# Two-layer model with four token-mixing branches and gated convolutional feed-forward

A Trainium2 kernel in Tile, and a series of changes to it. Each change is traced through the code, then its result is given.

Each layer normalises 256 tokens, runs four mixing branches (Fourier, grouped-query attention, an mLSTM and differential attention), merges them, projects, and applies a convolutional gated feed-forward block. `weights` loads fp32 weights into `raw` tiles and splits each into a `F32R` value `hi` and a remainder `lo`, and `mm3` accumulates three matmuls per product in PSUM. `Flow` keeps all TensorE work in program order and steps the branch generators within and between projections, so that their work fills gaps. Tiles share slots by tag in the `work` and `psum` pools, and the framework derives the semaphores from each tile's reads and writes.

## The inputs

The reference program's inputs, by name, type and shape:

~~~text
x: float32 [1, 256, 1024]
norm_mix_g: float32 [2, 1024]
w_in: float32 [2, 1024, 8976]
mlstm_gate_bias: float32 [2, 4, 4]
qk_norm_g: float32 [2, 2, 64]
mlstm_norm_g: float32 [2, 512]
diff_lambda: float32 [2, 4, 64]
diff_norm_g: float32 [2, 128]
rel_bias: float32 [32, 4]
w_branch: float32 [2, 4, 512, 1024]
w_out: float32 [2, 1024, 1024]
norm_ffn_g: float32 [2, 1024]
w_up: float32 [2, 1024, 5632]
conv_w: float32 [2, 3, 2816]
conv_b: float32 [2, 2816]
w_down: float32 [2, 2816, 1024]
final_norm_g: float32 [1024]
~~~

## The kernel

This version passes the check below. Parts that the changes do not touch are left out, as marked.

~~~python
import math
from contextlib import ExitStack
import numpy as np
import concourse.bass as bass
import concourse.tile as tile
from concourse import mybir
from concourse.masks import make_identity
F32 = mybir.dt.float32
F32R = mybir.dt.float32r
I32 = mybir.dt.int32
AF = mybir.ActivationFunctionType
ALU = mybir.AluOpType
AX = mybir.AxisListType
PSUM = bass.MemoryType.PSUM
DRAM = bass.MemoryType.DRAM
P = 128
S = 256
NT = S // P
D = 1024
KD = D // P
DEPTH = 2
BW = 512
HD = 64
DFF = 2816
NF = DFF // P
EPS = 1e-6
NEG = -1.0e30
URGENT = 1000
MIDS = 7
LATENCY = {
# ... lines 31 to 35 left out
EARLY = 2
FIRST_PLACE = 9
PAIR_BY = {0: ("AV", "AV", "AG", "VG"), 1: ("AV", "VG", "VG", "VG")}
LATE_BY = ("VG", "AV", "AV", "VG", "AV", "AV", "AV", "AV")
FIRST_AT = ("ys", "L"), ("vA", "caug"), ("qTb", "hc"), ("ys", "bk"), ("ys", "L"), ("ys", "L"), ("whi", "wlo")
FIRST_BY = (("AV", "AG", "VG", "AV", "AG", "AV", "AV"), ("VV", "AV", "GG", "VV", "AG", "AG", "AG"))
TILE_OPTS = {}
C_A, C_BQ, C_BK = 0, 512, 1024
C_CQ, C_CK, C_CV, C_CO, C_CG = 1280, 1792, 2304, 2816, 3328
C_DQ, C_DK, C_DV, C_GATE = 3344, 3856, 4368, 4880
def flip(ap):
    a = [list(v) for v in ap.ap]
    step, n = a[-1]
    a[-1] = [-step, n]
    return bass.AP(ap.tensor, ap.offset + step * (n - 1), a)
def swap(ap):
    a = [list(v) for v in ap.ap]
    step, n = a[2]
    a[2] = [-step, n]
    return bass.AP(ap.tensor, ap.offset + step * (n - 1), a)
class Flow:
    def __init__(self, nc, tc):
        self.nc, self.tc = nc, tc
        self.clock = 0.0
        self.tasks = []
        self.events = set()
    def mm(self, ps, lhsT, rhs, start, stop):
        passes = 1 if rhs.dtype == F32R else 4
        self.clock += passes * rhs.free_size() / 2400.0 + 0.003
        self.tc.keep_in_program_order(self.nc.tensor.matmul(ps, lhsT, rhs, start=start, stop=stop))
    def tr(self, ps, src, ident):
        self.clock += 0.107
        self.tc.keep_in_program_order(self.nc.tensor.transpose(ps, src, ident))
    def add(self, gen):
        task = [0.0, gen]
        self.tasks.append(task)
        self._step(task)
        return task
    def _step(self, task):
        try:
            v = next(task[1])
        except StopIteration:
            self.tasks.remove(task)
            return
        task[0] = v if isinstance(v, str) else self.clock + v
    def signal(self, name):
        self.events.add(name)
    def tick(self):
        for task in list(self.tasks):
            at = task[0]
            if at in self.events if isinstance(at, str) else self.clock >= at:
                self._step(task)
    def finish(self, task):
        while task in self.tasks:
            assert not isinstance(task[0], str) or task[0] in self.events, task[0]
            self._step(task)
def build(nc, tc, A, out):
    ctx = ExitStack()
    with ctx:
        const = ctx.enter_context(tc.tile_pool(name="const", bufs=1))
        work = ctx.enter_context(tc.tile_pool(name="work", bufs=1))
        psum = ctx.enter_context(tc.tile_pool(name="psum", bufs=4, space=PSUM))
        dram = ctx.enter_context(tc.tile_pool(name="dram", bufs=1, space=DRAM))
        body(nc, tc, A, out, const, work, psum, dram)
def body(nc, tc, A, out, const, work, psum, dram):
    seq = [0]
    flow = Flow(nc, tc)
    mm, tr = flow.mm, flow.tr
    def nm(tag):
        seq[0] += 1
        return f"{tag}_{seq[0]}"
    SLOTS = {"raw": 4, "whi": 3, "wlo": 3, "ys": 6, "L": 5, "gate": 2}
    def big(tag="L", dt=F32):
        cols = 1040 if tag in ("vA", "caug") else 1024
        return work.tile([P, cols], dt, tag=tag, name=nm(tag), bufs=SLOTS.get(tag, 1))
    def mid(dt=F32):
        return work.tile([P, 512], dt, tag="b2", name=nm("b2"), bufs=MIDS)
    def small(cols, dt=F32, tag="sm", bufs=4):
        return work.tile([P, cols], dt, tag=f"{tag}{cols}", name=nm(tag), bufs=bufs)
    def one(rows=P, dt=F32):
        return work.tile([P, S], dt, tag="b1", name=nm("b1"), bufs=8)[:rows]
    def acc():
        return psum.tile([P, 512], F32, tag="mm", name=nm("mm"), bufs=4)
    def scr():
        return psum.tile([P, 512], F32, tag="at", name=nm("at"), bufs=4)
    def load(name, shape, src):
        t = const.tile(list(shape), F32, tag=name, name=name)
        nc.sync.dma_start(t, src)
        return t
    engine = {"V": nc.vector, "G": nc.gpsimd}
    STD, ALT = ("whi", "wlo"), ("ys", "L")
    def weights(srcs, a, b, at=("whi", "wlo"), by="AV"):
        n = a * b
        raw = big("raw")
        hi, lo = (big(tag, F32R) for tag in at)
        r3 = raw[:, :n].rearrange("p (a b) -> p a b", a=a)
        if not isinstance(srcs, list):
            srcs = [(0, srcs)]
        for c0, src in srcs:
            nc.sync.dma_start(r3[:, :, c0 : c0 + src.shape[-1]], src)
        if by[0] == "A":
            nc.scalar.copy(hi[:, :n], raw[:, :n])
        else:
            engine[by[0]].tensor_copy(hi[:, :n], raw[:, :n])
        engine[by[1]].tensor_sub(lo[:, :n], raw[:, :n], hi[:, :n])
        return (
            hi[:, :n].rearrange("p (a b) -> p a b", a=a),
            lo[:, :n].rearrange("p (a b) -> p a b", a=a),
        )
    def rows_of(src):
        return src.rearrange("(k p) c -> p k c", p=P)
    def mm3(ps, lh, ll, rh, rl, first, last):
        mm(ps, lh, rh, first, False)
        mm(ps, lh, rl, False, False)
        mm(ps, ll, rh, False, last)
    def guess(v, cols):
        y = small(cols, tag="ry")
        nc.vector.tensor_scalar(y.bitcast(I32), v.bitcast(I32), -0.5, float(0x5F3759DF - (1 << 31)), ALU.mult, ALU.add)
        return y
    def rsqrt(ss, cols, scale):
        v = small(cols, tag="rv")
        nc.vector.tensor_scalar(v, ss, scale * 2.0 ** 26, EPS * 2.0 ** 26, ALU.mult, ALU.add)
        y = guess(v, cols)
        t = small(cols, tag="rt")
        for three in (3.0, 12.0, 768.0):
            nc.vector.tensor_mul(t, y, v)
            nc.vector.tensor_mul(t, t, y)
            nc.vector.scalar_tensor_tensor(y, t, three, y, ALU.subtract, ALU.mult)
        return y
    def rsqrt_of_two(ss):
        v = small(1, tag="rv")
        nc.vector.tensor_scalar(v, ss[:, 0:1], ss[:, 1:2], EPS * 2.0 ** 26, ALU.add, ALU.add)
        y = guess(v, 1)
        t = small(1, tag="rt")
        for three in (3.0, 12.0, 768.0):
            nc.vector.scalar_tensor_tensor(t, y, v, y, ALU.mult, ALU.mult)
            nc.vector.scalar_tensor_tensor(y, t, three, y, ALU.subtract, ALU.mult)
        return y
    ident = const.tile([P, P], F32, name="ident")
    make_identity(nc, ident)
    x_sb = [const.tile([P, D], F32, tag=f"x{t}", name=f"x{t}") for t in range(NT)]
    pairR = const.tile([P, 64], F32R, name="pairR")
    nc.vector.tensor_add(pairR, ident[:, 0:64], ident[:, 64:P])
    gpad = const.tile([P, NT, 4, 32], F32, name="gpad")
    nc.gpsimd.memset(gpad, 0.0)
    bias = const.tile([P, 4, 3 * P], F32, name="bias")
    def rel_bias():
# ... lines 183 to 187 left out
        ps = scr()
        mm(ps[:4], relb, onehot, True, True)
        tv = mid()[:4]
        nc.vector.tensor_copy(tv, ps[:4])
        rows = dram.tile([4, 512], F32, tag="rows", name="rows")
        nc.sync.dma_start(rows, tv)
        skew = dram.tile([4, P, 513], F32, tag="skew", name="skew")
        nc.sync.dma_start(
            bass.AP(skew.tensor, skew.offset, [[513, P], [P * 513, 4], [1, 512]]),
            bass.AP(rows.tensor, rows.offset, [[0, P], [512, 4], [1, 512]]),
        )
        nc.sync.dma_start(bias, bass.AP(skew.tensor, skew.offset + P - 1, [[512, P], [P * 513, 4], [1, 3 * P]]))
    top, low = slice(0, HD), slice(HD, P)
    def four(t):
        return t.rearrange("p (h s) -> p h s", h=4)
    def split_T(src_ps, hi, lo, scale=None):
        if scale is None:
            nc.scalar.copy(hi, src_ps)
            nc.vector.tensor_sub(lo, src_ps, hi)
        else:
            nc.scalar.activation(hi, src_ps, AF.Copy, scale=scale)
            nc.vector.scalar_tensor_tensor(lo, src_ps, scale, hi, ALU.mult, ALU.subtract)
    def transposed(src, t, hi, lo, scale=None, at=0):
        ps = scr()
        for j in range(4):
            tr(ps[:, j * P : (j + 1) * P], src[:, j * P : (j + 1) * P], ident)
        c = slice(t * P, (t + 1) * P)
        split_T(four(ps), hi[:, at : at + 4, c], lo[:, at : at + 4, c], scale)
    ends = {}
    def normed(t, g, emit, add=None):
        with tc.high_priority(offset=URGENT):
            ss = small(2, tag="ss")
            cs = slice(0, 512), slice(512, 1024)
            xs = [x_sb[t][:, c] for c in cs]
            ys = [mid() for _ in cs]
            for half in range(2):
                if add is not None:
                    nc.vector.tensor_add(xs[half], xs[half], add[half])
                nc.scalar.activation(mid(), xs[half], AF.Square, scale=2.0 ** 13 / math.sqrt(D), accum_out=ss[:, half : half + 1])
                if add is not None and half == 0:
                    nc.gpsimd.tensor_mul(ys[0], xs[0], g[:, cs[0]])
            r = rsqrt_of_two(ss)
            if add is None:
                nc.vector.scalar_tensor_tensor(ys[0], xs[0], r, g[:, cs[0]], ALU.mult, ALU.mult)
            else:
                ends[nc.scalar] = nc.scalar.activation(ys[0], ys[0], AF.Copy, scale=r)
            emit(0, ys[0])
            ends[nc.vector] = nc.vector.scalar_tensor_tensor(ys[1], xs[1], r, g[:, cs[1]], ALU.mult, ALU.mult)
            emit(1, ys[1])
    def normed_T(t, g, pair, add=None):
        halves = []
        normed(t, g, lambda half, xn: halves.append(xn), add)
        def place():
            with tc.high_priority(offset=URGENT):
                for half in range(2):
                    transposed(halves[half], t, *pair, at=4 * half)
        return place
    def wide_T(name):
        return (
            work.tile([P, KD, S], F32R, tag=name + "hi", name=nm(name)),
            work.tile([P, KD, S], F32R, tag=name + "lo", name=nm(name)),
        )
    def gain(src, tag, cols, eng=None):
        g = work.tile([P, cols], F32, tag=tag, name=nm(tag))
        (eng or nc.sync).dma_start(g, src.partition_broadcast(P))
        return g
    def win(layer, c0, width):
        return lambda k, per: rows_of(A["w_in"][layer, k * P : (k + per) * P, c0 : c0 + width])
    def tok_proj(lhs, srcs):
        hi, lo = lhs
        n = hi.shape[1]
        ps = [acc() for _ in range(NT)]
        for k0 in range(0, n, 2):
            wh, wl = weights(srcs(k0, 2), 2, 512)
            for k in (k0, k0 + 1):
                for t in range(NT):
                    c = slice(t * P, (t + 1) * P)
                    mm3(ps[t], hi[:, k, c], lo[:, k, c], wh[:, k - k0], wl[:, k - k0], k == 0, k == n - 1)
            if k0 + 2 < n:
                flow.tick()
        return ps
    def stacked(ps, pair):
        for dst, rows, others in ((pair[0], top, low), (pair[1], low, top)):
            nc.scalar.copy(dst[rows], ps[rows])
            nc.vector.tensor_sub(dst[others], ps[rows], dst[rows])
    def feat_proj(uT, layer, c0, emit):
        hi, lo = uT
        for pair in range(2):
            tiles = [weights(win(layer, c0 + pair * 256, 256)(k, 4), 4, 256) for k in (0, 4)]
            ps = acc()
            for j in range(2):
                for k in range(KD):
                    wh, wl = tiles[k // 4]
                    c = slice(j * P, (j + 1) * P)
                    mm3(ps[:, j * S : (j + 1) * S], wh[:, k % 4, c], wl[:, k % 4, c], hi[:, k, :], lo[:, k, :], k == 0, k == KD - 1)
                if j == 0:
                    flow.tick()
            emit(slice(pair * 2, pair * 2 + 2), ps.rearrange("p (j s) -> p j s", j=2))
            flow.tick()
    def ys_tiles():
        return tuple(big("ys", F32R).rearrange("p (k s) -> p k s", k=4) for _ in range(2))
    def kv_sets(layer):
        sets = []
        for k0, n in ((0, 3), (3, 3), (6, 2)):
            rows = slice(k0 * P, (k0 + n) * P)
            w = weights(
                [
                    (0, rows_of(A["w_in"][layer, rows, C_BK : C_BK + 256])),
                    (256, rows_of(A["w_in"][layer, rows, C_CG : C_CG + 16])),
                ],
                n,
                272,
                FIRST_AT[k0 // 3],
                FIRST_BY[layer][k0 // 3],
            )
            sets += [(w, i) for i in range(n)]
        return sets
    def q_sets(layer):
        return [weights(win(layer, C_BQ, 512)(k, 2), 2, 512, FIRST_AT[3 + k // 2], FIRST_BY[layer][3 + k // 2]) for k in range(0, KD, 2)]
    def first_blocks(uT, sets, qsets, places):
        hi, lo = uT
        kv, q = [acc() for _ in range(NT)], [acc() for _ in range(NT)]
        for t in range(NT):
            if places[t]:
                places[t]()
            c = slice(t * P, (t + 1) * P)
            for k in range(KD):
                (wh, wl), i = sets[k]
                mm3(kv[t][:, :272], hi[:, k, c], lo[:, k, c], wh[:, i], wl[:, i], k == 0, k == KD - 1)
            gv = kv[t][:, 256:272].rearrange("p (g h) -> p g h", g=4)
            nc.vector.tensor_copy(gpad[:, t, 0:2, 0:4], gv[:, 0::2])
            nc.vector.tensor_copy(gpad[:, t, 2:4, 0:4], gv[:, 1::2])
            for k in range(KD):
                wh, wl = qsets[k // 2]
                mm3(q[t], hi[:, k, c], lo[:, k, c], wh[:, k % 2], wl[:, k % 2], k == 0, k == KD - 1)
        return kv, q
    def gqa(ps_kv, ps_q, layer, ys):
        qkg = gain(A["qk_norm_g"][layer].rearrange("a d -> (a d)"), "qkg", 2 * HD)
        gq = big("gq")
        tab = gq[:, :512].rearrange("p (w a t d) -> p w a t d", w=2, a=2, t=NT)
        v_sb = gq[:, 512:768].rearrange("p (t c) -> p t c", t=NT)
        k0 = gq[:, 768:].rearrange("p (t c) -> p t c", t=NT)
        for w in range(2):
            g = qkg[:, w * HD : (w + 1) * HD]
# ... lines 332 to 335 left out
                    nc.vector.tensor_mul(tab[:, w, 1, t, to], rope[:, t, 1, to], g[:, fr])
        ssq = small(20, tag="ssq")
        kr = big("bk")[:, :512].rearrange("p (t j c) -> p t j c", t=NT, j=2)
        def roped(ps, heads, w, t, dst):
            shape = [P, heads, 2, 32]
            p4 = ps.rearrange("p (h a d) -> p h a d", h=heads, a=2)
            cc = tab[:, w, 0, t].rearrange("p (o a d) -> p o a d", o=1, a=2).to_broadcast(shape)
            sn = tab[:, w, 1, t].rearrange("p (o a d) -> p o a d", o=1, a=2).to_broadcast(shape)
            t1 = mid()[:, : heads * HD].rearrange("p (h a d) -> p h a d", h=heads, a=2)
            nc.vector.tensor_mul(t1, p4, cc)
            t2 = mid()[:, : heads * HD].rearrange("p (h a d) -> p h a d", h=heads, a=2)
            nc.vector.tensor_mul(t2, swap(p4), sn)
            nc.gpsimd.tensor_add(dst, t1, t2)
        def squares(ps, cols, heads, o):
            junk = mid()
            nc.scalar.activation(junk[:, :cols], ps, AF.Square)
            nc.vector.tensor_reduce(ssq[:, o : o + heads], junk[:, :cols].rearrange("p (h d) -> p h d", h=heads), AX.X, ALU.add)
        qr = []
        for t in range(NT):
            squares(ps_kv[t][:, :P], P, 2, 16 + 2 * t)
            roped(ps_kv[t][:, :P], 2, 1, t, k0[:, t].rearrange("p (h a d) -> p h a d", h=2, a=2))
            nc.scalar.copy(v_sb[:, t], ps_kv[t][:, P : 2 * P])
            squares(ps_q[t], 512, 8, 8 * t)
            q = mid()
            roped(ps_q[t], 8, 0, t, q.rearrange("p (h a d) -> p h a d", h=8, a=2))
# ... lines 361 to 364 left out
        for t in range(NT):
            r2 = rs[:, 16 + 2 * t : 18 + 2 * t].rearrange("p (h o) -> p h o", o=1).to_broadcast([P, 2, HD])
            for j in range(2):
                nc.vector.tensor_mul(kr[:, t, :, j * HD : (j + 1) * HD], k0[:, t].rearrange("p (h d) -> p h d", h=2), r2)
        yield LATENCY["gqa"][0]
        qs = [big(tag, F32R).rearrange("p (h s) -> p h s", h=4) for tag in ("qTb", "mg0")]
        k2 = big("mg1", F32R).rearrange("p (a j s) -> p a j s", a=2, j=2)
        kh, kl = k2[:, 0], k2[:, 1]
        for t in range(NT):
            ps = scr()
            for j in range(4):
                tr(ps[:, j * P : (j + 1) * P], qr[t][:, j * P : (j + 1) * P], ident)
            stacked(four(ps), [q2[:, :, t * P : (t + 1) * P] for q2 in qs])
        ps = scr().rearrange("p (t j c) -> p j t c", t=NT, j=2)
        for t in range(NT):
            for j in range(2):
                tr(ps[:, j, t], kr[:, t, j], ident)
        nc.scalar.copy(kh.rearrange("p j (t c) -> p j t c", t=NT), ps)
        nc.vector.tensor_sub(kl.rearrange("p j (t c) -> p j t c", t=NT), ps, kh.rearrange("p j (t c) -> p j t c", t=NT))
        yield LATENCY["gqa"][1]
        def scores(t, g):
            ps = [scr() for _ in range(2)]
            for i in range(2):
                for par in range(2):
                    q2 = qs[par][:, 2 * g + i, t * P : (t + 1) * P]
                    mm(ps[par][:, i * S : (i + 1) * S], q2, kh[:, g], True, False)
                    mm(ps[par][:, i * S : (i + 1) * S], q2, kl[:, g], False, True)
            pes = []
            for par in range(2):
                h0 = 4 * g + par
                mx = small(2, tag="mx")
                nc.vector.tensor_reduce(mx, ps[par].rearrange("p (j s) -> p j s", j=2), AX.X, ALU.max)
                nmx = small(2, tag="nmx")
                nc.vector.scalar_tensor_tensor(nmx, mx, -1.0, rs8[:, 8 * t + h0 : 8 * t + h0 + 3 : 2], ALU.mult, ALU.mult)
                pe = mid()
                sums = small(2, tag="bsum")
                for i in range(2):
                    h = h0 + 2 * i
                    nc.scalar.activation(pe[:, i * S : (i + 1) * S], ps[par][:, i * S : (i + 1) * S], AF.Exp, bias=nmx[:, i : i + 1], scale=rs8[:, 8 * t + h : 8 * t + h + 1], accum_out=sums[:, i : i + 1])
                nc.vector.reciprocal(sums, sums)
                for i in range(2):
# ... lines 406 to 408 left out
        def flips(pes):
            pTs = []
            for pe in pes:
                ps = scr()
                for j in range(4):
                    tr(ps[:, j * P : (j + 1) * P], pe[:, j * P : (j + 1) * P], ident)
                pT = mid()
                nc.scalar.copy(pT, ps)
                pTs.append(pT)
            return pTs
        def values(t, g, pTs):
            av = scr()[:, :S].rearrange("p (i q) -> p i q", i=2)
            for par in range(2):
                pT = pTs[par].rearrange("p (i st q) -> p st i q", i=2, st=NT)
                for st in range(NT):
                    mm(av[(top, low)[par]], v_sb[:, st, g * HD : (g + 1) * HD], pT[:, st], st == 0, st == NT - 1)
            hs, c = slice(2 * g, 2 * g + 2), slice(t * P, (t + 1) * P)
            split_T(av, ys[0][:, hs, c], ys[1][:, hs, c])
# ... lines 427 to 438 left out
    def fourier(a, ys):
        H = P + 1
        for c in range(0, 4, 2):
            z_ps = scr()
            for j in range(2):
                for t in range(NT):
                    mm(z_ps[:, j * S : (j + 1) * S], a[t][:, (c + j) * P : (c + j + 1) * P], dft[:, t], t == 0, t == NT - 1)
            z = mid()
            nc.scalar.copy(z, z_ps)
            yield LATENCY["fourier"][0]
            w_ps = scr()
            for j in range(2):
                o = j * S
                mm(w_ps[:, o : o + H], bd[:, 0], z[:, o : o + H], True, True)
                mm(w_ps[:, o + H : o + S], bd[:, 1], z[:, o + H : o + S], True, True)
            uv = mid().rearrange("p (j s) -> p j s", j=2)
            nc.scalar.copy(uv, w_ps.rearrange("p (j s) -> p j s", j=2))
            y = mid().rearrange("p (j s) -> p j s", j=2)
            nc.gpsimd.tensor_sub(y[:, :, 1:P], uv[:, :, 1:P], uv[:, :, H:S])
            nc.vector.tensor_add(flip(y[:, :, H:S]), uv[:, :, 1:P], uv[:, :, H:S])
            nc.vector.tensor_copy(y[:, :, 0 : H : P], uv[:, :, 0 : H : P])
            nc.scalar.copy(ys[0][:, c : c + 2, :], y)
            nc.vector.tensor_sub(ys[1][:, c : c + 2, :], y, ys[0][:, c : c + 2, :])
    def mlstm(layer, got, ys):
        gb = work.tile([P, 1], F32, tag="gb", name=nm("gb"))
        nc.vector.memset(gb, 0.0)
        for g, d in ((0, 0), (2, 1), (1, 2), (3, 3)):
            nc.sync.dma_start(gb[32 * d : 32 * d + 4, :], A["mlstm_gate_bias"][layer, g].rearrange("(h o) -> h o", o=1))
        yield LATENCY["mlstm"][0]
        ps_g = scr()
        for t in range(NT):
            tr(ps_g[:, t * P : (t + 1) * P], gpad[:, t].rearrange("p g c -> p (g c)"), ident)
        R = 64
# ... lines 472 to 483 left out
        RT = work.tile([P, S], F32, tag="rowT", name=nm("rowT"))
        aR = RT[0:R]
        nc.vector.tensor_sub(aR, ig, bc)
        M = one(R)
        m1 = work.tile([R, 1], F32, tag="m1", name=nm("m1"))
# ... lines 489 to 502 left out
        MM = one(dt=F32R)
# ... lines 504 to 514 left out
        acol = work.tile([P, NT, 64], F32, tag="acol", name=nm("acol"))
        ecol = work.tile([P, NT, P], F32, tag="ecol", name=nm("ecol"))
# ... lines 517 to 520 left out
        ktok = got["ck"]
        kT = big().rearrange("p (h s) -> p h s", h=4)
        for t in range(NT):
            ps = scr()
# ... lines 525 to 530 left out
        sc = float(P) ** -0.5
        caug = big("caug").rearrange("p (h c) -> p h c", h=8)
        kws = []
        for d in range(2):
# ... lines 535 to 541 left out
        for d in range(2):
            for hp in range(2):
                ps = scr().rearrange("p (j c) -> p j c", j=2)
                for j in range(2):
                    h = 2 * hp + j
                    mm(ps[:, j, 0:130], kws[d][:, h * P : (h + 1) * P], vA[:, d, h, :], True, True)
                nc.scalar.copy(caug[:, d * 4 + 2 * hp : d * 4 + 2 * hp + 2, :], ps[:, :, 0:130])
            yield LATENCY["mlstm"][5]
        yield f"cq{layer}"
        qT = got["cq"]
        yield LATENCY["mlstm"][6]
        hc = big("hc")
        hcs = [hc[:, t * 512 : (t + 1) * 512] for t in range(NT)]
        qkss = {}
        def dots(c):
            cs = slice(c * P, (c + 1) * P)
            qk = scr()
            for h in range(4):
                mm(qk[:, h * P : (h + 1) * P], kT[:, h, cs], qT[:, h, cs], True, True)
            qkss[c] = mid()
            nc.scalar.activation(qkss[c], qk, AF.Copy, scale=sc)
        def decays(d):
            ws = [mid() for _ in range(NT)]
            for hp in range(2):
                ep = scr().rearrange("p (j s) -> p j s", j=2)
                for j in range(2):
                    r = d * 32 + 2 * hp + j
                    mm(ep[:, j], pairR[:, r : r + 1].to_broadcast([P, P]), MM, True, True)
                for c in range(NT):
                    for j in range(2):
                        h = 2 * hp + j
                        r = d * 32 + h
                        o = slice(h * P, (h + 1) * P)
                        nc.vector.scalar_tensor_tensor(ws[c][:, o], ep[:, j, c * P : (c + 1) * P], acol[:, c, r : r + 1], cmask[:, d], ALU.add, ALU.add)
            for c in range(NT):
                nc.scalar.activation(ws[c], ws[c], AF.Exp)
                nc.gpsimd.tensor_mul(ws[c], qkss[c], ws[c])
            return ws
        def outputs(c, d, st):
            cs = slice(c * P, (c + 1) * P)
            num = work.tile([P, 4, 130], F32, tag="num", name=nm("num"), bufs=2)
            for hp in range(2):
                ps = scr().rearrange("p (j c) -> p j c", j=2)
                for j in range(2):
                    h = 2 * hp + j
                    mm(ps[:, j, 0:130], st[:, h * P : (h + 1) * P], vA[:, c, h, :], True, True)
                nc.scalar.copy(num[:, 2 * hp : 2 * hp + 2, :], ps[:, :, 0:130])
                if c != d:
                    ps = scr().rearrange("p (j c) -> p j c", j=2)
                    for j in range(2):
                        h = 2 * hp + j
                        mm(ps[:, j, 0:130], qT[:, h, cs], caug[:, d * 4 + h, :], True, True)
                    for j in range(2):
                        h = 2 * hp + j
                        r = d * 32 + h
                        nc.vector.scalar_tensor_tensor(num[:, h, :], ps[:, j, 0:130], ecol[:, c, r : r + 1], num[:, h, :], ALU.mult, ALU.add)
            den = small(4, tag="den")
            d3 = den.rearrange("p (h o) -> p h o", o=1)
            nc.vector.scalar_tensor_tensor(d3, num[:, :, P : P + 1], -1.0, num[:, :, P : P + 1], ALU.mult, ALU.max)
            nc.vector.tensor_max(den, den, ecol[:, c, 64 + d * 32 : 64 + d * 32 + 4])
            rec = small(4, tag="drec")
            nc.vector.reciprocal(rec, den)
            for h in range(4):
                dst = hcs[c][:, h * P : (h + 1) * P]
                if d == 0:
                    nc.vector.tensor_scalar(dst, num[:, h, 0:P], rec[:, h : h + 1], None, ALU.mult)
                else:
                    nc.vector.scalar_tensor_tensor(dst, num[:, h, 0:P], rec[:, h : h + 1], dst, ALU.mult, ALU.add)
        def finish(t):
            og = got["co"][t]
            sq = mid()
            nc.scalar.activation(sq, hcs[t], AF.Square)
            ss = small(4, tag="css")
            nc.vector.tensor_reduce(ss, four(sq), AX.X, ALU.add)
            r = rsqrt(ss, 4, 1.0 / P)
            for h in range(4):
                c = slice(h * P, (h + 1) * P)
                nc.vector.scalar_tensor_tensor(og[:, c], hcs[t][:, c], r[:, h : h + 1], og[:, c], ALU.mult, ALU.mult)
        dots(0)
        dots(1)
        ws = decays(0)
        yield LATENCY["mlstm"][7]
        outputs(0, 0, ws[0])
        yield LATENCY["mlstm"][8]
        outputs(1, 0, ws[1])
        ws = decays(1)
        yield LATENCY["mlstm"][9]
        outputs(0, 1, ws[0])
        yield f"co{layer}"
        finish(0)
        yield LATENCY["mlstm"][10]
        outputs(1, 1, ws[1])
        finish(1)
        yield LATENCY["mlstm"][11]
# ... lines 636 to 682 left out
        def flips(s):
            ps = scr()
            for jh in range(2):
                for st in range(NT):
                    j = jh * 2 + st
                    tr(ps[:, j * P : (j + 1) * P], s[:, jh, st * P : (st + 1) * P], ident)
            wT = mid()
            nc.scalar.copy(wT, ps)
            return wT
# ... lines 692 to 745 left out
        def step(t, half, k, w):
            h, l = mT[k // 4]
            c = slice(t * P, (t + 1) * P)
            mm3(ps[t][half], h[:, k % 4, c], l[:, k % 4, c], w[0][:, k % 2], w[1][:, k % 2], k == 0, k == KD - 1)
        def tile_of(kh, half, at):
            return weights(rows_of(A["w_out"][layer, kh * P : (kh + 2) * P, half * 512 : (half + 1) * 512]), 2, 512, at, LATE_BY[kh + half])
# ... lines 752 to 777 left out
    LAG, HOLD = 4, 16
    def ffn(layer, vT, places):
        cv_raw = work.tile([88, P], F32, tag="cvr", name=nm("cvr"))
        nc.sync.dma_start(cv_raw[0:66], A["conv_w"][layer].rearrange("j (c p) -> (j c) p", p=P))
        nc.sync.dma_start(cv_raw[66:88], A["conv_b"][layer].rearrange("(c p) -> c p", p=P))
        cv = work.tile([P, 88], F32, tag="cv", name=nm("cv"))
# ... lines 784 to 789 left out
        def up_tiles(pair):
            res = []
            for part in range(2):
                c0 = part * DFF + pair * 2 * P
                res.append([])
                for i in range(2):
                    rows = slice(i * 4 * P, (i + 1) * 4 * P)
                    at = places_of.get(pair, ([ALT, ALT, X1, X2], [STD, STD, STD, ALT])[pair % 2])[2 * part + i]
                    res[-1].append(weights(rows_of(A["w_up"][layer, rows, c0 : c0 + 2 * P]), 4, 2 * P, at, PAIR_BY.get(pair, ('AV',) * 4)[2 * part + i]))
            return res
        def down_tile(f):
            at = last_downs.get(f, (X3, ALT)[f % 2])
            return weights(A["w_down"][layer, f * P : (f + 1) * P, :].rearrange("p (a c) -> p a c", a=2), 2, 512, at)
        def up(ps, tiles, j):
            fc = slice(j * P, (j + 1) * P)
            for k in range(KD):
                wh, wl = tiles[k // 4]
                mm3(ps, wh[:, k % 4, fc], wl[:, k % 4, fc], vT[0][:, k, :], vT[1][:, k, :], k == 0, k == KD - 1)
        def hidden(f, a, lin, pair_h):
            cvt = one()
            nc.scalar.activation(cvt, a, AF.Identity, bias=cv[:, 66 + f : 67 + f], scale=cv[:, NF + f : NF + f + 1])
            nc.vector.scalar_tensor_tensor(cvt[:, 1:S], a[:, 0 : S - 1], cv[:, f : f + 1], cvt[:, 1:S], ALU.mult, ALU.add)
            nc.vector.scalar_tensor_tensor(cvt[:, 0 : S - 1], a[:, 1:S], cv[:, 2 * NF + f : 2 * NF + f + 1], cvt[:, 0 : S - 1], ALU.mult, ALU.add)
            nc.scalar.activation(cvt, cvt, AF.Gelu_apprx_tanh)
            nc.vector.tensor_mul(cvt, cvt, lin)
            hh, hl = pair_h[:, f % 2, 0], pair_h[:, f % 2, 1]
            nc.scalar.copy(hh, cvt)
            (nc.vector if f >= NF - 3 else nc.gpsimd).tensor_sub(hl, cvt, hh)
            return hh, hl
        d_ps = []
        hs, dn = {}, {}
        def down(f, t, halves=(0, 1)):
            if not d_ps:
                d_ps.extend([acc() for _ in range(2)] for _ in range(NT))
            c = slice(t * P, (t + 1) * P)
            h, w = hs[f], dn[f]
            for half in halves:
                mm3(d_ps[t][half], h[0][:, c], h[1][:, c], w[0][:, half], w[1][:, half], f == 0, f == NF - 1)
        def first_pair(pair_h):
            tiles = up_tiles(0)
            outs = []
            for t in range(NT):
                if places[t]:
                    places[t]()
                c = slice(t * P, (t + 1) * P)
                ps = acc()
                for part in range(2):
                    for k in range(KD):
                        wh, wl = tiles[part][k // 4]
                        mm3(ps[:, part * S : (part + 1) * S], vT[0][:, k, c], vT[1][:, k, c], wh[:, k % 4], wl[:, k % 4], k == 0, k == KD - 1)
                o = mid()
                nc.scalar.copy(o, ps)
                outs.append(o)
            ps = [scr().rearrange("p (a s) -> p a s", a=2) for _ in range(2)]
            for t in range(NT):
                for j in range(2):
                    for part in range(2):
                        c = slice(part * S + j * P, part * S + (j + 1) * P)
                        tr(ps[j][:, part, t * P : (t + 1) * P], outs[t][:, c], ident)
                if t == 0:
                    yield
            for j in range(2):
                hs[j] = hidden(j, ps[j][:, 0], ps[j][:, 1], pair_h)
        for f in range(NF):
            if f % 2 == 0:
                tag = ("gate", "mg0", "mg1", "gate")[f // 2 % 4]
                pair_h = big(tag, F32R).rearrange("p (j a s) -> p j a s", j=2, a=2)
                if f == 0:
                    begun = first_pair(pair_h)
                    next(begun)
                elif f == 2:
                    with tc.issue_after(ends[nc.vector].ins), tc.issue_after(ends[nc.scalar].ins):
                        tiles = up_tiles(1)
                else:
                    tiles = up_tiles(f // 2)
            if f < 2:
                continue
            ps = scr().rearrange("p (a s) -> p a s", a=2)
            for part in range(2):
                up(ps[:, part], tiles[part], f % 2)
                if f == 2 and part == 0:
                    for _ in begun:
                        pass
# ... lines 873 to 890 left out
    def load_x(t):
        for half in range(2):
            c = slice(half * 512, (half + 1) * 512)
            nc.sync.dma_start(x_sb[t][:, c], A["x"][0, t * P : (t + 1) * P, c])
# ... lines 895 to 901 left out
    for layer in range(DEPTH):
# ... lines 903 to 918 left out
        flow.tick()
        ps = tok_proj(uT, win(layer, C_CK, 512))
        got["ck"] = big().rearrange("p (t c) -> p t c", t=NT)
        for t in range(NT):
            nc.scalar.copy(got["ck"][:, t], ps[t])
        flow.signal(f"ck{layer}")
        flow.tick()
        ps = tok_proj(uT, win(layer, C_CV, 512))
        got["cv"] = big("vA").rearrange("p (t h c) -> p t h c", t=NT, h=4)
        nc.gpsimd.memset(got["cv"][:, :, :, P : P + 2], 1.0)
        for t in range(NT):
            nc.scalar.copy(got["cv"][:, t, :, 0:P], four(ps[t]))
        flow.signal(f"cv{layer}")
        flow.tick()
        got["cq"] = big().rearrange("p (h s) -> p h s", h=4)
        feat_proj(uT, layer, C_CQ, lambda hs, ps: nc.scalar.copy(got["cq"][:, hs], ps))
        flow.signal(f"cq{layer}")
        flow.tick()
        ps = tok_proj(uT, win(layer, C_A, 512))
        a = [mid() for _ in range(NT)]
        for t in range(NT):
# ... lines 940 to 943 left out
        flow.finish(t_b)
        dq = [big(tag, F32R).rearrange("p (h s) -> p h s", h=4) for tag in ("qTb", "gq")]
        feat_proj(uT, layer, C_DQ, lambda hs, ps: stacked(ps, [q2[:, hs] for q2 in dq]))
        gC = gain(A["mlstm_norm_g"][layer], "gC", 512)
        ps = tok_proj(uT, win(layer, C_CO, 512))
        got["co"] = []
        for t in range(NT):
            og = mid()
            nc.scalar.activation(og, ps[t], AF.Tanh, scale=0.5)
            nc.vector.scalar_tensor_tensor(og, og, 1.0, gC, ALU.add, ALU.mult)
            got["co"].append(og)
        flow.signal(f"co{layer}")
        flow.tick()
        dk = [big(tag, F32R).rearrange("p (h s) -> p h s", h=4) for tag in ("L", "bk", "dx", "gate")]
        def keys(hs, ps):
            for k2, l2, rows, others in ((dk[0], dk[2], top, low), (dk[1], dk[3], low, top)):
                nc.scalar.copy(k2[rows, hs], ps[rows])
                nc.scalar.copy(k2[others, hs], ps[rows])
                for side in (rows, others):
                    nc.vector.tensor_sub(l2[side, hs], ps[rows], k2[rows, hs])
        feat_proj(uT, layer, C_DK, keys)
        ps = tok_proj(uT, win(layer, C_DV, 512))
        dv = big().rearrange("p (t c) -> p t c", t=NT)
        for t in range(NT):
            nc.scalar.copy(dv[:, t], ps[t])
        ys["d"] = ys_tiles()
        flow.tick()
        t_d = flow.add(diff(layer, dq, dk, dv, ys["d"]))
        merged = [big(f"mg{t}") for t in range(NT)]
        merge(uT, layer, 1, ys["b"], t_b, merged, True)
        merge(uT, layer, 2, ys["c"], t_c, merged, False)
        merge(uT, layer, 0, ys["a"], t_a, merged, False)
        mT = [[big(dt=F32R).rearrange("p (k s) -> p k s", k=4) for _ in range(2)] for _ in range(2)]
        def between(half):
            if half == 1:
                for t in range(NT):
                    transposed(merged[t][:, :512], t, *mT[0], scale=0.5)
        merge(uT, layer, 3, ys["d"], t_d, merged, False, between)
        vT = wide_T("uT")
        g = gain(A["norm_ffn_g"][layer], "gB", D)
        places = out_proj(layer, merged, mT, g, vT)
        last = layer == DEPTH - 1
        g = gain(A["final_norm_g"] if last else A["norm_mix_g"][layer + 1], "gB", D)
        if not last:
            uT = wide_T("uT")
        nexts = []
        for t, add in ffn(layer, vT, places):
            if last:
                if add is not None:
                    def store(half, y, t=t):
                        nc.sync.dma_start(out[0, t * P : (t + 1) * P, half * 512 : (half + 1) * 512], y)
                    normed(t, g, store, add)
            elif add is None:
                nexts[0]()
                nexts[0] = None
# ... lines 999 to 1001 left out
def _constants():
# ... lines 1003 to 1014 left out
    col = np.tile(np.arange(64, dtype=f4), S // 64)
# ... lines 1016 to 1039 left out
def kernel(**inputs):
# ... lines 1041 to 1046 left out
    for name, a in given.items():
        arrays[f"in_{name}_dram"] = a
        args[name] = nc.dram_tensor(f"in_{name}_dram", a.shape, mybir.dt.from_np(a.dtype), kind="ExternalInput").ap()
    out = nc.dram_tensor("out_0_dram", (1, S, D), F32, kind="ExternalOutput").ap()
# ... lines 1051 to 1055 left out
~~~

## The check

Each version is built for the chip and then run in the instruction-level simulator with its race detector on. The run must end, and the outputs must be finite and agree with the reference within bounds. A version can fail by a data race (a PSUM bank conflict among them), a semaphore race, a deadlock, NaN or inf, wrong values, a read of memory that it has not written, or a refusal by the build. The simulator fills memory that was never written with NaN and refuses most reads of bytes that still belong to an earlier tile. Tile gives a tile its slot at its first write; tiles of one tag take their slots in the order in which the code first writes them, while other ready work may be reordered; a deadlock over slots is found when the kernel is built.

## Change 1, to the kernel above

~~~diff
--- before.py
+++ after.py
@@ -224,8 +224,8 @@
                 if add is not None:
                     nc.vector.tensor_add(xs[half], xs[half], add[half])
                 nc.scalar.activation(mid(), xs[half], AF.Square, scale=2.0 ** 13 / math.sqrt(D), accum_out=ss[:, half : half + 1])
-                if add is not None and half == 0:
-                    nc.gpsimd.tensor_mul(ys[0], xs[0], g[:, cs[0]])
+            if add is not None:
+                nc.vector.tensor_mul(ys[0], xs[0], g[:, cs[0]])
             r = rsqrt_of_two(ss)
             if add is None:
                 nc.vector.scalar_tensor_tensor(ys[0], xs[0], r, g[:, cs[0]], ALU.mult, ALU.mult)
@@ -298,7 +298,6 @@
                 n,
                 272,
                 FIRST_AT[k0 // 3],
-                FIRST_BY[layer][k0 // 3],
             )
             sets += [(w, i) for i in range(n)]
         return sets
~~~

In `normed` with `add`, the multiply of `xs[0]` by `g` moves from GpSimd inside the loop to VectorE after it, and `kv_sets` takes the default split `AV`. Two things are to be checked: whether every `b2` tile still gets a slot when both `Square` outputs are first written before `ys[0]`, and whether no ScalarE or VectorE split in `kv_sets` waits for a slot freed only by work queued behind it.

With `add` given, one call of `normed` first writes four `b2` tiles: two `Square` outputs, `ys[0]` and `ys[1]`. No line reads a `Square` output, so its slot returns when that `Square` ends. Formerly `ys[0]` was held while the second `Square` output was written; now both `Square` outputs take their slots before any `ys` tile does, which is the order of the `add is None` path. The second `Square` needs `add[1]`, whose producers were all traced before the call, and none of them uses `ys[0]`. The scaling of `ys[0]` needed `rsqrt_of_two(ss)`, hence both sums, in any case. So `b2` gains no circular wait.

In `kv_sets` the letters become `AV`. Tags, code order of first writes and the matmuls reading the tiles are unchanged. The ScalarE copy needs only `raw`; the VectorE subtraction needs `raw` and `hi`. Neither takes data from later work, and ready work may pass a split that lacks a slot. `lo` is still the remainder of whatever rounding `hi` received, so values hold too.

Verdict: it passes the check.

Result: the version passed the check.

## Change 2, to the kernel above

~~~diff
--- before.py
+++ after.py
@@ -303,7 +303,7 @@
             sets += [(w, i) for i in range(n)]
         return sets
     def q_sets(layer):
-        return [weights(win(layer, C_BQ, 512)(k, 2), 2, 512, FIRST_AT[3 + k // 2], FIRST_BY[layer][3 + k // 2]) for k in range(0, KD, 2)]
+        return [weights(win(layer, C_BQ, 512)(k, 2), 2, 512, FIRST_AT[3 + k // 2]) for k in range(0, KD, 2)]
     def first_blocks(uT, sets, qsets, places):
         hi, lo = uT
         kv, q = [acc() for _ in range(NT)], [acc() for _ in range(NT)]
@@ -345,7 +345,7 @@
             nc.vector.tensor_mul(t1, p4, cc)
             t2 = mid()[:, : heads * HD].rearrange("p (h a d) -> p h a d", h=heads, a=2)
             nc.vector.tensor_mul(t2, swap(p4), sn)
-            nc.gpsimd.tensor_add(dst, t1, t2)
+            nc.vector.tensor_add(dst, t1, t2)
         def squares(ps, cols, heads, o):
             junk = mid()
             nc.scalar.activation(junk[:, :cols], ps, AF.Square)
~~~

The weight splits in `q_sets` all take the default `AV`, and the final add in `roped` moves from GpSimd to VectorE. Two things are to be checked: whether each split in `q_sets` can get its `ys`, `bk`, `L`, `whi` or `wlo` slot without waiting for work queued behind it on ScalarE or VectorE, and whether `t1`, `t2` and `dst` in `roped` stay ordered and within the `b2` slots.

`q_sets` makes four sets, for `k` of 0, 2, 4 and 6, at `("ys", "bk")`, `("ys", "L")` twice and `("whi", "wlo")`. They ask for three of six `ys` slots, two of five `L`, the one `bk`, and one of three each in `whi` and `wlo`. Dropping the letters moves one subtraction in layer 0, and one copy and three subtractions in layer 1; tags, order of first writes and reading matmuls stay. The copy needs `raw`, the subtraction `raw` and `hi`, and neither needs later ScalarE or VectorE results. Ready work may pass a split that is short of a slot, so the new engines add no link to any slot wait.

In `roped`, VectorE writes `t1`, then `t2`, and the add reads both, so its operands come from work ahead of it and a tracked dependency orders them. `q` is still first written by that add, after `t1` and `t2`. For `t` of 1 the add into `q` needs, of `gqa`'s own `b2` tiles, no more than the earlier `q`, one `junk`, `t1`, `t2` and the new `q`: five, against `MIDS = 7`.

Verdict: it passes the check.

Result: the version passed the check.

## Change 3, to the kernel above

~~~diff
--- before.py
+++ after.py
@@ -386,9 +386,10 @@
             ps = [scr() for _ in range(2)]
             for i in range(2):
                 for par in range(2):
+                    rows = (top, low)[par]
                     q2 = qs[par][:, 2 * g + i, t * P : (t + 1) * P]
                     mm(ps[par][:, i * S : (i + 1) * S], q2, kh[:, g], True, False)
-                    mm(ps[par][:, i * S : (i + 1) * S], q2, kl[:, g], False, True)
+                    mm(ps[par][:, i * S : (i + 1) * S], q2[rows], kl[rows, g], False, True)
             pes = []
             for par in range(2):
                 h0 = 4 * g + par
~~~

In `scores`, the second matmul of each pair now contracts only the 64 partitions `rows` of `q2` and `kl` rather than all 128. Two things are to be checked: whether `rows` selects the high part of `q2` for each `par`, with the matching `kl` values, so that only a negligible product is dropped, and whether the 64-row matmul accumulates correctly onto the 128-row one in `ps[par]`.

`stacked` writes `pair[0]` with the rounded value in `top` and its remainder in `low`, and `pair[1]` the other way round. `(top, low)[par]` is therefore the rounded half of `qs[par]` for both values of `par`. `kr` holds each key head twice, at `j * HD` for `j` of 0 and 1, so after the transposes both halves of `kh` and `kl` carry the same key. The first matmul still gives rounded plus remainder query times `kh`; the second now gives the rounded query times `kl`. Only remainder times remainder goes, a second-order term that `mm3` omits as well.

`q2[rows]` keeps 128 columns, so both matmuls write the same 128 partitions and 256 columns. The first, with start set, sets the written-bits there, and by the PSUM page of the Trainium skill a matmul without it then adds. Each bank finishes its `i = 0` pair before the `i = 1` start clears bits. Row starts 0 and 64 are legal, and the two row halves write different banks, `ps[0]` and `ps[1]`.

Verdict: it passes the check.

Result: the version passed the check.
